# Transformer block: pooling mixer, dilated attention, squared-ReLU MLP, RMS norms

A Trainium2 kernel in Tile, and a series of changes to it. Each change is traced through the code, then its result is given.

One list, `order`, holds the weight loads of the input, output, up and down projections; each load of 8 KiB per partition is used in two steps, and a loop over steps splits weights ahead, issues `products` and runs follow-up work queued with `at`. Every operand of the projection, pool-mix, score and value products is kept as a high and a low F32R part, so that TensorE forms each of these products from three of the four part products in PSUM. Form A puts tokens on the output partitions with 512 columns per token tile, and form B puts features there, with the sums of the high and low activation parts side by side. ScalarE and VectorE evacuate the sums; the largest operands lie in pool `big`, whose tags `"setA"` and `"setB"` are reused from phase to phase. The norm factors are applied after the matmuls, and tile dependencies order writers, readers and slot reuse.

## The reference

~~~python
import jax, jax.numpy as jnp
from jax import lax
import numpy as np
D_MODEL = 2048
BATCH = 1
SEQ = 256
DEPTH = 1
MIX_WIDTH = D_MODEL
POOL_WIDTH = MIX_WIDTH // 2
POOL_WINDOWS = (2, 4, 8, 16)
POOL_GROUP = POOL_WIDTH // len(POOL_WINDOWS)
ATTN_WIDTH = MIX_WIDTH - POOL_WIDTH
HEAD_DIM = 128
N_HEADS = ATTN_WIDTH // HEAD_DIM
DILATED_PATTERNS = ((128, 1), (512, 4), (2048, 16))
MAX_WINDOW = max(w for w, _ in DILATED_PATTERNS)
Q_BLOCK = 128
IN_WIDTH = POOL_WIDTH + 3 * ATTN_WIDTH
D_FF = 4 * D_MODEL
NORM_EPS = 1e-6
kernel_name = "hybrid_pool_dilated_attn_block"
def rmsnorm(x, g):
    xf = x.astype(jnp.float32)
    y = xf * lax.rsqrt(jnp.mean(xf * xf, axis=-1, keepdims=True) + NORM_EPS)
    return (y * g.astype(jnp.float32)).astype(x.dtype)
def alibi_slopes():
    return 2.0 ** (-8.0 * jnp.arange(1, N_HEADS + 1, dtype=jnp.float32) / N_HEADS)
def pool_mixer(u, pool_w, pool_scale):
    B, S, _ = u.shape
    uf = u.astype(jnp.float32)
    cs = jnp.cumsum(uf, axis=1)
    pos = jnp.arange(1, S + 1, dtype=jnp.float32)[None, :, None]
    diffs = []
    for g, w in enumerate(POOL_WINDOWS):
        c = cs[..., g * POOL_GROUP:(g + 1) * POOL_GROUP]
        trailing = c - jnp.pad(c, ((0, 0), (w, 0), (0, 0)))[:, :S]
        mean = trailing / jnp.minimum(pos, float(w))
        diffs.append(mean - uf[..., g * POOL_GROUP:(g + 1) * POOL_GROUP])
    d = jnp.stack(diffs, axis=2).astype(u.dtype)
    y = jnp.einsum('bsgc,gcf->bsgf', d, pool_w).reshape(B, S, POOL_WIDTH)
    return y * pool_scale
def dilated_attention(q, k, v, slopes):
    B, S, H, Dh = q.shape
    scale = Dh ** -0.5
    kp = jnp.pad(k, ((0, 0), (MAX_WINDOW, 0), (0, 0), (0, 0)))
    vp = jnp.pad(v, ((0, 0), (MAX_WINDOW, 0), (0, 0), (0, 0)))
    qi = jnp.arange(Q_BLOCK)
    def block(b0):
        qb = lax.dynamic_slice_in_dim(q, b0, Q_BLOCK, axis=1).astype(jnp.float32) * scale
        kwin = lax.dynamic_slice_in_dim(kp, b0, Q_BLOCK + MAX_WINDOW, axis=1)
        vwin = lax.dynamic_slice_in_dim(vp, b0, Q_BLOCK + MAX_WINDOW, axis=1)
        ms, dens, nums = [], [], []
        for window, dil in DILATED_PATTERNS:
            dist = jnp.arange(window // dil + 1) * dil
            idx = qi[:, None] + MAX_WINDOW - dist[None, :]
            valid = (b0 + qi)[:, None] >= dist[None, :]
            kg = jnp.take(kwin, idx, axis=1).astype(jnp.float32)
            vg = jnp.take(vwin, idx, axis=1).astype(jnp.float32)
            s = jnp.einsum('bqhd,bqjhd->bqhj', qb, kg)
            s = s - slopes[:, None] * dist.astype(jnp.float32)[None, :]
            s = jnp.where(valid[None, :, None, :], s, -jnp.inf)
            m = jnp.max(s, axis=-1)
            p = jnp.exp(s - m[..., None])
            ms.append(m)
            dens.append(jnp.sum(p, axis=-1))
            nums.append(jnp.einsum('bqhj,bqjhd->bqhd', p, vg))
        m_all = jnp.stack(ms)
        w = jnp.exp(m_all - jnp.max(m_all, axis=0))
        den = jnp.sum(w * jnp.stack(dens), axis=0)
        num = jnp.sum(w[..., None] * jnp.stack(nums), axis=0)
        return num / den[..., None]
    starts = jnp.arange(S // Q_BLOCK) * Q_BLOCK
    out = lax.map(block, starts)
    return out.transpose(1, 0, 2, 3, 4).reshape(B, S, H * Dh).astype(q.dtype)
def setup_inputs(seed: int = 0) -> dict:
    key = jax.random.key(seed)
    ks = jax.random.split(key, 12)
    f32 = jnp.float32
    x = jax.random.normal(ks[0], (BATCH, SEQ, D_MODEL), f32)
    norm_mix_g = 1.0 + 0.05 * jax.random.normal(ks[1], (DEPTH, D_MODEL), f32)
    w_in = jax.random.normal(ks[2], (DEPTH, D_MODEL, IN_WIDTH), f32) * D_MODEL ** -0.5
    pool_w = jax.random.normal(ks[3], (DEPTH, len(POOL_WINDOWS), POOL_GROUP, POOL_GROUP), f32) * POOL_GROUP ** -0.5
    pool_scale = 1.0 + 0.1 * jax.random.normal(ks[4], (DEPTH, POOL_WIDTH), f32)
    pool_out_norm_g = 1.0 + 0.05 * jax.random.normal(ks[5], (DEPTH, POOL_WIDTH), f32)
    attn_out_norm_g = 1.0 + 0.05 * jax.random.normal(ks[6], (DEPTH, ATTN_WIDTH), f32)
    w_out = jax.random.normal(ks[7], (DEPTH, MIX_WIDTH, D_MODEL), f32) * MIX_WIDTH ** -0.5
    norm_mlp_g = 1.0 + 0.05 * jax.random.normal(ks[8], (DEPTH, D_MODEL), f32)
    w_up = jax.random.normal(ks[9], (DEPTH, D_MODEL, D_FF), f32) * D_MODEL ** -0.5
    w_down = jax.random.normal(ks[10], (DEPTH, D_FF, D_MODEL), f32) * D_FF ** -0.5
    norm_final_g = 1.0 + 0.05 * jax.random.normal(ks[11], (D_MODEL,), f32)
    return {"x": x, "norm_mix_g": norm_mix_g, "w_in": w_in, "pool_w": pool_w,
            "pool_scale": pool_scale, "pool_out_norm_g": pool_out_norm_g,
            "attn_out_norm_g": attn_out_norm_g, "w_out": w_out, "norm_mlp_g": norm_mlp_g,
            "w_up": w_up, "w_down": w_down, "norm_final_g": norm_final_g}
def reference(x, norm_mix_g, w_in, pool_w, pool_scale, pool_out_norm_g, attn_out_norm_g,
              w_out, norm_mlp_g, w_up, w_down, norm_final_g):
    B, S, _ = x.shape
    slopes = alibi_slopes()
    for l in range(DEPTH):
        h = rmsnorm(x, norm_mix_g[l])
        proj = h @ w_in[l]
        u = proj[..., :POOL_WIDTH]
        qkv = proj[..., POOL_WIDTH:].reshape(B, S, 3, N_HEADS, HEAD_DIM)
        y_pool = rmsnorm(pool_mixer(u, pool_w[l], pool_scale[l]), pool_out_norm_g[l])
        y_attn = rmsnorm(dilated_attention(qkv[:, :, 0], qkv[:, :, 1], qkv[:, :, 2], slopes),
                         attn_out_norm_g[l])
        x = x + jnp.concatenate([y_pool, y_attn], axis=-1) @ w_out[l]
        h = rmsnorm(x, norm_mlp_g[l])
        x = x + jnp.square(jax.nn.relu(h @ w_up[l])) @ w_down[l]
    return rmsnorm(x, norm_final_g)
_drawn_inputs = setup_inputs
def setup_inputs(seed=0):
    import zlib
    import numpy as np
    out = dict(_drawn_inputs(seed))
    spreads = {}
    factors = {}
    for name, (base, spread) in spreads.items():
        noise = np.random.default_rng([zlib.crc32(name.encode()), seed]).standard_normal(out[name].shape)
        drawn = base * np.exp(spread * noise) if base else spread * noise
        out[name] = __import__('jax').numpy.asarray(drawn.astype(out[name].dtype))
    for name, factor in factors.items():
        out[name] = (out[name] * factor).astype(out[name].dtype)
    return out
~~~

## The kernel

This version passes the check below.

~~~python
from contextlib import ExitStack
import concourse.bass as bass
import concourse.tile as tile
from concourse import mybir
from concourse._compat import with_exitstack
F32 = mybir.dt.float32
F32R = mybir.dt.float32r
AF = mybir.ActivationFunctionType
OP = mybir.AluOpType
AX = mybir.AxisListType
P = 128
S = 256
TT = S // P
D = 2048
KT = D // P
POOL = 1024
HD = 128
GROUPS = 4
GW = POOL // GROUPS
DFF = 8192
CA = 512
CB = 256
EPS = 1e-6
SCALE = HD ** -0.5
AHEAD = 4
RAW_AHEAD = 3
WARM = 18
@with_exitstack
def hybrid_block(ctx: ExitStack, tc: tile.TileContext, xT, x, w_v, w_qkp, w_out, w_up, w_down,
                 pool_w, pool_scale, g_mix, g_cat, g_mlp, g_final, ident_in, negdist_in, lncount_in, out):
    nc = tc.nc
    ctx.enter_context(tc.manual_schedule())
    const = ctx.enter_context(tc.tile_pool(name="const", bufs=1))
    big = ctx.enter_context(tc.tile_pool(name="big", bufs=1))
    wraw = ctx.enter_context(tc.tile_pool(name="wraw", bufs=RAW_AHEAD + 1))
    wsplit = ctx.enter_context(tc.tile_pool(name="wsplit", bufs=AHEAD + 1))
    work = ctx.enter_context(tc.tile_pool(name="work", bufs=2))
    small = ctx.enter_context(tc.tile_pool(name="small", bufs=2))
    ps_acc = ctx.enter_context(tc.tile_pool(name="ps_acc", bufs=2, space=bass.MemoryType.PSUM))
    ps_tp = ctx.enter_context(tc.tile_pool(name="ps_tp", bufs=2, space=bass.MemoryType.PSUM))
    ps_at = ctx.enter_context(tc.tile_pool(name="ps_at", bufs=1, space=bass.MemoryType.PSUM))
    st = {}
    warm = const.tile([P, 1], F32, name="warm")
    nc.vector.memset(warm, 1.0)
    nc.scalar.activation(warm, warm, AF.Sqrt)
    zeros = const.tile([P, 256], mybir.dt.bfloat16, name="zeros")
    nc.vector.memset(zeros, 0.0)
    idle = ps_tp.tile([P, 256], F32, name="tp")
    for _ in range(WARM):
        nc.tensor.matmul(idle, zeros[:, :P], zeros, start=True, stop=True)
    gmix = const.tile([P, KT], F32, name="gmix")
    nc.gpsimd.dma_start(gmix, g_mix)
    h_op = big.tile([P, KT, 2, S], F32R, name="h_op", tag="setA")
    xt = big.tile([P, KT, S], F32, name="xt", tag="setB")
    def put(op, kt, src, gain):
        nc.scalar.activation(op[:, kt, 0], src, AF.Copy, scale=gain)
        nc.vector.scalar_tensor_tensor(op[:, kt, 1], src, gain, op[:, kt, 0].bitcast(F32),
                                       op0=OP.mult, op1=OP.subtract)
    def rsqrt_mean(ssq, n, name):
        width = ssq.shape[-1]
        m = small.tile([P, width], F32, name=name + "_m", tag="rs_m%d" % width)
        nc.vector.tensor_scalar(m, ssq, 1.0 / n, EPS, op0=OP.mult, op1=OP.add)
        s = small.tile([P, width], F32, name=name + "_s", tag="rs_s%d" % width)
        nc.scalar.activation(s, m, AF.Sqrt)
        r0 = small.tile([P, width], F32, name=name + "_r0", tag="rs_r0%d" % width)
        nc.vector.reciprocal(r0, s)
        t = small.tile([P, width], F32, name=name + "_t", tag="rs_t%d" % width)
        nc.vector.tensor_tensor(t, r0, r0, op=OP.mult)
        nc.vector.tensor_tensor(t, t, m, op=OP.mult)
        nc.vector.tensor_scalar(t, t, -0.5, 1.5, op0=OP.mult, op1=OP.add)
        r = const.tile([P, width], F32, name=name)
        nc.vector.tensor_tensor(r, r0, t, op=OP.mult)
        return r
    order = []
    raws, splits, accs, tasks = {}, {}, {}, {}
    def load(t, pieces=1, of=None):
        if t >= len(order):
            return
        if t not in raws:
            raws[t] = wraw.tile([P, 2048], F32, name="raw")
        n = 2048 // pieces
        for i in of or range(pieces):
            c = slice(i * n, (i + 1) * n)
            nc.sync.dma_start(raws[t][:, c], order[t]["w"][:, c])
    def split(s, pieces=1, of=None, by_vector=False):
        t, half = divmod(s, 2)
        if t >= len(order):
            return
        src = raws[t][:, half * 1024:(half + 1) * 1024]
        if s not in splits:
            splits[s] = (wsplit.tile([P, 1024], F32R, name="w_hi"), wsplit.tile([P, 1024], F32R, name="w_lo"))
        hi, lo = splits[s]
        n = 1024 // pieces
        for i in of or range(pieces):
            c = slice(i * n, (i + 1) * n)
            if by_vector:
                nc.vector.tensor_copy(hi[:, c], src[:, c])
            else:
                nc.scalar.activation(hi[:, c], src[:, c], AF.Copy)
            nc.vector.tensor_tensor(lo[:, c], src[:, c], hi[:, c].bitcast(F32), op=OP.subtract)
    whole, halves = (slice(0, CA),), (slice(0, CA // 2), slice(CA // 2, CA))
    def cuts_of(key, tt):
        return halves if tt == 1 and key == order[-1]["key"] else whole
    def sums(key, tt, cut):
        if cut in halves:
            n = halves.index(cut)
            if ("end", n) not in st:
                st["end", n] = ps_at.tile([P, CA], F32, name="end", tag=("sc", "pv")[n])
            return st["end", n][:, cut]
        return accs[key][:, tt, cut]
    def products(s, tts=range(TT), only=None, drop=True):
        t, half = divmod(s, 2)
        o = order[t]
        if half == 0 and o["first"]:
            accs[o["key"]] = ps_acc.tile([P, 2, 512], F32, name="acc")
        acc = accs[o["key"]]
        op = o["operand"]()
        hi, lo = splits[s]
        if drop:
            del splits[s]
        kts = o["kts"]
        kts = kts[half * len(kts) // 2:(half + 1) * len(kts) // 2]
        for i, kt in enumerate(kts):
            first = o["first"] and half == 0 and i == 0
            last = o["last"] and half == 1 and i == len(kts) - 1
            if o["form"] == "A":
                for tt in tts:
                    q = slice(tt * P, (tt + 1) * P)
                    a_hi, a_lo = op[:, kt, 0, q], op[:, kt, 1, q]
                    for cut in only or cuts_of(o["key"], tt):
                        p = sums(o["key"], tt, cut)
                        c = slice(i * CA + cut.start, i * CA + cut.stop)
                        nc.tensor.matmul(p, a_hi, hi[:, c], start=first, stop=False)
                        nc.tensor.matmul(p, a_hi, lo[:, c], start=False, stop=False)
                        nc.tensor.matmul(p, a_lo, hi[:, c], start=False, stop=last)
            else:
                for b in range(2):
                    c = slice(i * CB + b * P, i * CB + (b + 1) * P)
                    nc.tensor.matmul(acc[:, b], hi[:, c], op[:, kt].rearrange("p a s -> p (a s)"),
                                     start=first, stop=False)
                    nc.tensor.matmul(acc[:, b, S:], lo[:, c], op[:, kt, 0], start=False, stop=last)
    def add_a(w, key, kqs, operand, end):
        for n, kq in enumerate(kqs):
            order.append(dict(form="A", w=w(kq), kts=[kq * 4 + i for i in range(4)], key=key, first=n == 0,
                              last=n == len(kqs) - 1, operand=operand, end=end if n == len(kqs) - 1 else None))
    def add_b(w, key, operand, end):
        for n in range(2):
            order.append(dict(form="B", w=w(n), kts=[n * 8 + i for i in range(8)], key=key, first=n == 0,
                              last=n == 1, operand=operand, end=end if n == 1 else None))
    def at(step, f, *a):
        tasks.setdefault(step, []).append((f, a))
    def joined(key):
        acc = accs.pop(key)
        cross = work.tile([P, 2, S], F32, name="cross", tag="cross")
        nc.scalar.activation(cross, acc[:, :, S:], AF.Copy)
        z = work.tile([P, 2, S], F32, name="z", tag="z")
        nc.vector.tensor_tensor(z, acc[:, :, :S], cross, op=OP.add)
        return z
    def square_x(n):
        t = xt[:, n * 4:n * 4 + 4]
        nc.scalar.activation(t, t, AF.Square)
        nc.gpsimd.tensor_tensor(t[:, :2], t[:, :2], t[:, 2:], op=OP.add)
        if n == 0:
            st["sq", "x"] = const.tile([P, S], F32, name="sq_x")
            nc.gpsimd.tensor_tensor(st["sq", "x"], t[:, 0], t[:, 1], op=OP.add)
        else:
            for i in range(2):
                nc.gpsimd.tensor_tensor(st["sq", "x"], st["sq", "x"], t[:, i], op=OP.add)
    def norm_x():
        square_sums("x", D)
        st["rq"] = const.tile([P, TT], F32, name="rq")
        nc.vector.tensor_scalar(st["rq"], st["r", "x"], SCALE, None, op0=OP.mult)
    def spread_rx():
        p = ps_tp.tile([P, S], F32, name="tp")
        for tt in range(TT):
            nc.tensor.transpose(p[:, tt * P:(tt + 1) * P], st["r", "x"][:, tt:tt + 1].to_broadcast([P, P]), ident)
        st["rrow"] = const.tile([P, S], F32, name="rrow")
        nc.vector.tensor_copy(st["rrow"], p)
    def scaled(key):
        z = joined(key)
        nc.vector.tensor_tensor(z, z, st["rrow"][:, None, :].to_broadcast([P, 2, S]), op=OP.mult)
        return z
    def evac_qk(step, key):
        z = scaled(key) if key[0] == "k" else joined(key)
        t = work.tile([P, 2, 2, S], F32R, name=key[0] + "T", tag=key[0] + "T", bufs=2 if key[0] == "q" else 1)
        st[key] = t
        nc.scalar.activation(t[:, :, 0], z, AF.Copy)
        nc.vector.tensor_tensor(t[:, :, 1], z, t[:, :, 0].bitcast(F32), op=OP.subtract)
        if key[0] == "k":
            for i in range(2):
                h = key[1] * 2 + i
                b = step + 3 + 4 * i
                at(b, scores, h)
                at(b + 4, turn_p, h)
                at(b + 7, weigh, h)
            if key[1] == 3:
                at(step + 17, square_sums, "attn", POOL)
    def evac_v(step, key):
        acc = accs.pop(key)
        t = big.tile([P, TT, 2, CA], F32R, name="v_parts", tag="v%d" % key[1])
        st[key] = t
        for tt in range(TT):
            r = st["r", "x"][:, tt:tt + 1]
            nc.scalar.activation(t[:, tt, 0], acc[:, tt], AF.Copy, scale=r)
            nc.vector.scalar_tensor_tensor(t[:, tt, 1], acc[:, tt], r, t[:, tt, 0].bitcast(F32),
                                           op0=OP.mult, op1=OP.subtract)
    def scores(h):
        q, k = st["q", h // 2][:, h % 2], st["k", h // 2][:, h % 2]
        bias = work.tile([P, 384], F32, name="bias", tag="bias", bufs=1)
        nc.vector.scalar_tensor_tensor(bias, negdist, 2.0 ** -(h + 1), lncount, op0=OP.mult, op1=OP.add)
        p = ps_at.tile([P, 384], F32, name="sc", tag="sc")
        for qs, n, c in ((slice(P, 2 * P), S, slice(0, S)), (slice(0, P), P, slice(S, S + P))):
            nc.tensor.matmul(p[:, c], q[:, 0, qs], k[:, 0, :n], start=True, stop=False)
            nc.tensor.matmul(p[:, c], q[:, 0, qs], k[:, 1, :n], start=False, stop=False)
            nc.tensor.matmul(p[:, c], q[:, 1, qs], k[:, 0, :n], start=False, stop=True)
        s = work.tile([P, 384], F32, name="s", tag="s", bufs=1)
        for tt, c in ((1, slice(0, S)), (0, slice(S, S + P))):
            nc.vector.scalar_tensor_tensor(s[:, c], p[:, c], st["rq"][:, tt:tt + 1], bias[:, c],
                                           op0=OP.mult, op1=OP.add)
        m = small.tile([P, TT], F32, name="m", tag="m")
        nc.vector.tensor_reduce(m[:, 1:2], s[:, :S], axis=AX.X, op=OP.max, negate=True)
        nc.vector.tensor_reduce(m[:, 0:1], s[:, S:], axis=AX.X, op=OP.max, negate=True)
        den = small.tile([P, TT], F32, name="den", tag="den")
        e = work.tile([P, 384], F32, name="e", tag="e")
        nc.scalar.activation(e[:, :S], s[:, :S], AF.Exp, bias=m[:, 1:2], accum_out=den[:, 1:2])
        nc.scalar.activation(e[:, S:], s[:, S:], AF.Exp, bias=m[:, 0:1], accum_out=den[:, 0:1])
        rden = small.tile([P, TT], F32, name="rden", tag="rden")
        nc.vector.reciprocal(rden, den)
        nc.vector.tensor_scalar(e[:, :S], e[:, :S], rden[:, 1:2], None, op0=OP.mult)
        nc.vector.tensor_scalar(e[:, S:], e[:, S:], rden[:, 0:1], None, op0=OP.mult)
        st["e", h] = e
    def turn_p(h):
        e = st.pop(("e", h))
        p = ps_tp.tile([P, 384], F32, name="tp")
        for to, of in ((0, 2), (1, 0), (2, 1)):
            nc.tensor.transpose(p[:, to * P:(to + 1) * P], e[:, of * P:(of + 1) * P], ident)
        eT = work.tile([P, 2, 384], F32R, name="eT", tag="eT", bufs=1)
        nc.scalar.activation(eT[:, 0], p, AF.Copy)
        nc.vector.tensor_tensor(eT[:, 1], p, eT[:, 0].bitcast(F32), op=OP.subtract)
        st["eT", h] = eT
    def weigh(h):
        eT = st.pop(("eT", h))
        v = st["v", h // 4]
        c = slice(h % 4 * HD, (h % 4 + 1) * HD)
        p = ps_at.tile([P, S], F32, name="pv", tag="pv")
        for kt, o, e in ((0, slice(0, S), slice(0, S)), (1, slice(P, S), slice(S, S + P))):
            nc.tensor.matmul(p[:, o], v[:, kt, 0, c], eT[:, 0, e], start=kt == 0, stop=False)
            nc.tensor.matmul(p[:, o], v[:, kt, 0, c], eT[:, 1, e], start=False, stop=False)
            nc.tensor.matmul(p[:, o], v[:, kt, 1, c], eT[:, 0, e], start=False, stop=kt == 1)
        put(y_op(), 8 + h, p, gcat[:, 8 + h:9 + h])
        squares("attn", p, 1.0, h == 0)
    def y_op():
        if "y" not in st:
            st["y"] = big.tile([P, KT, 2, S], F32R, name="y_op", tag="setB")
        return st["y"]
    def squares(name, src, scale, first):
        if first:
            st["sq", name] = const.tile([P, S], F32, name="sq_" + name)
            nc.scalar.activation(st["sq", name], src, AF.Square, scale=scale)
        else:
            t = work.tile([P, S], F32, name="sqt", tag="sqt", bufs=1)
            nc.scalar.activation(t, src, AF.Square, scale=scale)
            nc.gpsimd.tensor_tensor(st["sq", name], st["sq", name], t, op=OP.add)
    def square_sums(name, n):
        p = ps_tp.tile([P, TT], F32, name="tp")
        for tt in range(TT):
            nc.tensor.matmul(p[:, tt:tt + 1], st["sq", name][:, tt * P:(tt + 1) * P], ones, start=True, stop=True)
        st["r", name] = rsqrt_mean(p, n, "r_" + name)
    def evac_pool(step, key):
        g = key[1]
        a = u = scaled(key)
        w = 1
        for n in range(g + 1):
            b = work.tile([P, 2, S], F32, name="win", tag="cross")
            nc.vector.tensor_tensor(b[:, :, w:], a[:, :, w:], a[:, :, :S - w], op=OP.add)
            nc.vector.tensor_copy(b[:, :, :w], a[:, :, :w])
            a, w = b, 2 * w
        nc.vector.tensor_tensor(a[:, :, :w], a[:, :, :w], rpos[:, None, :w].to_broadcast([P, 2, w]), op=OP.mult)
        nc.vector.tensor_scalar(a[:, :, w:], a[:, :, w:], 1.0 / w, None, op0=OP.mult)
        nc.vector.tensor_tensor(a, a, u, op=OP.subtract)
        d = work.tile([P, 2, 2, S], F32R, name="d", tag="qT")
        def part():
            nc.scalar.activation(d[:, :, 0], a, AF.Copy)
            nc.vector.tensor_tensor(d[:, :, 1], a, d[:, :, 0].bitcast(F32), op=OP.subtract)
        at(step + 1, part)
        def mix():
            p = ps_at.tile([P, 2, S], F32, name="sc", tag="sc")
            for b in range(2):
                for k in range(2):
                    c = slice((g * 2 + k) * GW + b * P, (g * 2 + k) * GW + (b + 1) * P)
                    w_hi, w_lo = (part[:, c] for part in st["pw"])
                    nc.tensor.matmul(p[:, b], w_hi, d[:, k, 0], start=k == 0, stop=False)
                    nc.tensor.matmul(p[:, b], w_hi, d[:, k, 1], start=False, stop=False)
                    nc.tensor.matmul(p[:, b], w_lo, d[:, k, 0], start=False, stop=k == 1)
            for b in range(2):
                n = g * 2 + b
                put(y_op(), n, p[:, b], gpool[:, n:n + 1])
                squares("pool", p[:, b], psc[:, n:n + 1], n == 0)
        at(step + 6, mix)
        if g == GROUPS - 1:
            at(step + 10, square_sums, "pool", POOL)
    def h_operand():
        return h_op
    for kind, n in (("v", 0), ("q", 0), ("k", 0), ("p", 0), ("q", 1), ("k", 1), ("p", 1), ("v", 1),
                    ("p", 2), ("q", 2), ("k", 2), ("p", 3), ("q", 3), ("k", 3)):
        if kind == "v":
            add_a(lambda kq, n=n: w_v[n, kq], ("v", n), range(4), h_operand, evac_v)
        else:
            base, f = {"p": (0, evac_pool), "q": (4, evac_qk), "k": (8, evac_qk)}[kind]
            add_b(lambda i, n=base + n: w_qkp[n, i], (kind, n), h_operand, f)
    def load_rows():
        st["xr"] = [big.tile([P, D], F32, name="xr", tag="late%d" % tt) for tt in range(TT)]
        for tt in range(TT):
            nc.sync.dma_start(st["xr"][tt], x[tt * P:(tt + 1) * P, :])
    def evac_out(step, key):
        name, c = key
        acc = accs.pop(key)
        xr = st["xr"]
        cols = slice(c * CA, (c + 1) * CA)
        for tt in range(TT):
            nc.vector.scalar_tensor_tensor(xr[tt][:, cols], acc[:, tt], st["r", name][:, tt:tt + 1], xr[tt][:, cols],
                                           op0=OP.mult, op1=OP.add)
        if name == "pool":
            return
        if c == 0:
            st["x1"] = big.tile([P, KT, 2, S], F32R, name="x1_op", tag="setA")
        x1 = st["x1"]
        def turn(i):
            p = ps_tp.tile([P, 2, S], F32, name="tp")
            for b in range(2):
                k = c * 4 + 2 * i + b
                for tt in range(TT):
                    nc.tensor.transpose(p[:, b, tt * P:(tt + 1) * P], xr[tt][:, k * P:(k + 1) * P], ident)
            for b in range(2):
                k = c * 4 + 2 * i + b
                put(x1, k, p[:, b], gmlp[:, k:k + 1])
        at(step + 1, turn, 0)
        at(step + 1, turn, 1)
        for tt in range(TT):
            at(step + 2, row_squares, "ss1", tt, c, cols)
        if c == 3:
            at(step + 6, norm_x1)
    def row_squares(name, tt, n, cols):
        if name not in st:
            st[name] = const.tile([P, TT, 5], F32, name=name)
        junk = work.tile([P, CA], F32, name="junk", tag="cross")
        nc.scalar.activation(junk[:, :cols.stop - cols.start], st["xr"][tt][:, cols], AF.Square,
                             accum_out=st[name][:, tt, n:n + 1])
    def row_norm(name, tts, n):
        ss = small.tile([P, len(tts)], F32, name=name + "_t", tag="ssf%d" % len(tts))
        nc.vector.tensor_reduce(ss, st[name][:, tts.start:tts.stop, :n], axis=AX.X, op=OP.add)
        return rsqrt_mean(ss, D, "%s_r%d" % (name, tts.start))
    def norm_x1():
        r = row_norm("ss1", range(TT), 4)
        st["r1sq"] = const.tile([P, TT], F32, name="r1sq")
        nc.vector.tensor_tensor(st["r1sq"], r, r, op=OP.mult)
    n_in = 2 * len(order)
    for name, kqs in (("pool", (0, 1)), ("attn", (2, 3))):
        for c in range(4):
            add_a(lambda kq, c=c: w_out[c, kq], (name, c), kqs, y_op, evac_out)
    def evac_up(step, key):
        b, c = key[1:]
        if c == 0:
            st["act", b] = big.tile([P, KT, 2, S], F32R, name="act", tag="setB")
        act = st["act", b]
        z = joined(key)
        nc.vector.scalar_tensor_tensor(z, z, 0.0, z, op0=OP.max, op1=OP.mult)
        k = slice(2 * c, 2 * c + 2)
        nc.scalar.activation(act[:, k, 0], z, AF.Copy)
        nc.vector.tensor_tensor(act[:, k, 1], z, act[:, k, 0].bitcast(F32), op=OP.subtract)
    def evac_down(step, key):
        b, c = key[1:]
        acc = accs.pop(key)
        xr = st["xr"]
        cols = slice(c * CA, (c + 1) * CA)
        for tt in range(TT):
            nc.vector.scalar_tensor_tensor(xr[tt][:, cols], acc[:, tt], st["r1sq"][:, tt:tt + 1], xr[tt][:, cols],
                                           op0=OP.mult, op1=OP.add)
        if b == 3:
            for tt in range(TT):
                row_squares("ss2", tt, c, cols)
                nc.vector.tensor_tensor(xr[tt][:, cols], xr[tt][:, cols], st["gfin"][:, cols], op=OP.mult)
    for b in range(4):
        for c in range(8):
            add_b(lambda i, b=b, c=c: w_up[b * 8 + c, i], ("u", b, c), lambda: st["x1"], evac_up)
        for c in range(4):
            add_a(lambda kq, b=b, c=c: w_down[b, c, kq], ("d", b, c), range(4), lambda b=b: st["act", b], evac_down)
    def load_xT(k0, n):
        nc.sync.dma_start(xt[:, k0:k0 + n], xT[:, k0:k0 + n, :])
    def put_xT(k0, n):
        for k in range(k0, k0 + n):
            put(h_op, k, xt[:, k], gmix[:, k:k + 1])
    load_xT(0, 1)
    load(0, pieces=4, of=(0,))
    load_xT(1, 1)
    load(0, pieces=4, of=(1,))
    load_xT(2, 2)
    load(0, pieces=4, of=(2, 3))
    for t in (1, 2, 3):
        for half in range(2):
            load_xT(4 * t + 2 * half, 2)
            load(t, pieces=4, of=(2 * half, 2 * half + 1))
    split(0, pieces=2, of=(0,), by_vector=True)
    put_xT(0, 1)
    put_xT(1, 1)
    split(0, pieces=2, of=(1,))
    put_xT(2, 2)
    split(1, pieces=2)
    put_xT(4, 2)
    split(2, pieces=2)
    put_xT(6, 2)
    split(3, pieces=2)
    put_xT(8, 2)
    for i in range(3):
        at(i, put_xT, 10 + 2 * i, 2)
    for n in range(4):
        at(2 + n, square_x, n)
    at(9, norm_x)
    at(11, spread_rx)
    ident = const.tile([P, P], F32, name="ident")
    nc.gpsimd.dma_start(ident, ident_in)
    gcat = const.tile([P, KT], F32, name="gcat")
    nc.gpsimd.dma_start(gcat, g_cat)
    gmlp = const.tile([P, KT], F32, name="gmlp")
    nc.gpsimd.dma_start(gmlp, g_mlp)
    psc = const.tile([P, 8], F32, name="psc")
    nc.gpsimd.dma_start(psc, pool_scale)
    negdist = const.tile([P, 384], F32, name="negdist")
    lncount = const.tile([P, 384], F32, name="lncount")
    ones = const.tile([P, 1], F32, name="ones")
    nc.gpsimd.memset(ones, 1.0)
    rpos = const.tile([P, 16], F32, name="rpos")
    for n in range(16):
        nc.gpsimd.memset(rpos[:, n:n + 1], 1.0 / (n + 1))
    gpool = const.tile([P, 8], F32, name="gpool")
    nc.gpsimd.tensor_tensor(gpool, gcat[:, :8], psc, op=OP.mult)
    def load_bias():
        nc.sync.dma_start(negdist, negdist_in)
        nc.sync.dma_start(lncount, lncount_in)
    def load_pool_w():
        st["pw_raw"] = wraw.tile([P, 2048], F32, name="raw")
        nc.sync.dma_start(st["pw_raw"], pool_w)
    def split_pool_w(half):
        if half == 0:
            st["pw"] = (big.tile([P, 2048], F32R, name="pw_hi", tag="late0"),
                        big.tile([P, 2048], F32R, name="pw_lo", tag="late1"))
        c = slice(half * 1024, (half + 1) * 1024)
        hi, lo = (part[:, c] for part in st["pw"])
        nc.scalar.activation(hi, st["pw_raw"][:, c], AF.Copy)
        nc.vector.tensor_tensor(lo, st["pw_raw"][:, c], hi.bitcast(F32), op=OP.subtract)
    def load_final():
        st["gfin"] = big.tile([P, D], F32, name="gfin", tag="v0")
        nc.sync.dma_start(st["gfin"], g_final.to_broadcast([P, D]))
    def halve_final():
        nc.scalar.activation(st["gfin"], st["gfin"], AF.Copy, scale=-0.5)
    at(10, load_bias)
    at(11, load_pool_w)
    at(14, split_pool_w, 0)
    at(16, split_pool_w, 1)
    at(n_in, load_rows)
    at(n_in + 60, load_final)
    at(n_in + 68, halve_final)
    def finish(tt, cuts):
        xr = st["xr"][tt]
        ss = st["ss2"][:, tt]
        base = D - CA
        for n, cut in enumerate(cuts):
            cols = slice(base + cut.start, base + cut.stop)
            nc.vector.scalar_tensor_tensor(xr[:, cols], sums(order[-1]["key"], tt, cut), st["r1sq"][:, tt:tt + 1],
                                           xr[:, cols], op0=OP.mult, op1=OP.add)
            row_squares("ss2", tt, 3 + n, cols)
            if n == len(cuts) - 2:
                nc.vector.tensor_tensor(ss[:, 2:3], ss[:, 2:3], ss[:, 3:4], op=OP.add)
        last = ss[:, 2 + len(cuts):3 + len(cuts)]
        m = small.tile([P, 1], F32, name="m_end", tag="m_end")
        nc.vector.tensor_scalar(m, last, ss[:, 2:3], 1.0 / D, op0=OP.add, op1=OP.mult)
        s = small.tile([P, 1], F32, name="s_end", tag="s_end")
        nc.scalar.activation(s, m, AF.Sqrt)
        r0 = small.tile([P, 1], F32, name="r0_end", tag="r0_end")
        nc.vector.reciprocal(r0, s)
        t = small.tile([P, 1], F32, name="t_end", tag="t_end")
        nc.vector.scalar_tensor_tensor(t, r0, r0, m, op0=OP.mult, op1=OP.mult)
        r = small.tile([P, 1], F32, name="r_end", tag="r_end")
        nc.vector.scalar_tensor_tensor(r, t, -3.0, r0, op0=OP.add, op1=OP.mult)
        for n, (c0, c1) in enumerate(((0, 256), (256, 768), (768, 1280), (1280, 1536), (1536, 2048))):
            cols = slice(c0, c1)
            if c0 >= base:
                nc.vector.scalar_tensor_tensor(xr[:, cols], xr[:, cols], r, st["gfin"][:, cols],
                                               op0=OP.mult, op1=OP.mult)
            elif n % 2:
                nc.scalar.activation(xr[:, cols], xr[:, cols], AF.Copy, scale=r)
            else:
                nc.vector.tensor_scalar(xr[:, cols], xr[:, cols], r, None, op0=OP.mult)
            nc.sync.dma_start(out[tt * P:(tt + 1) * P, cols], xr[:, cols])
    def sum_early():
        ss = st["ss2"]
        nc.vector.tensor_tensor(ss[:, :, 2:3], ss[:, :, 2:3], ss[:, :, 1:2], op=OP.add)
        nc.vector.scalar_tensor_tensor(ss[:, :, 2:3], ss[:, :, 0:1], D * EPS, ss[:, :, 2:3], op0=OP.add, op1=OP.add)
    n_steps = 2 * len(order)
    at(n_steps - 6, sum_early)
    tail = 4
    for s in range(n_steps - tail):
        split(s + AHEAD, pieces=2 if s < 4 else 1)
        if s % 2 == 0:
            load(s // 2 + RAW_AHEAD + 1)
        products(s)
        t, half = divmod(s, 2)
        if half == 1 and order[t]["end"]:
            if t == 3:
                at(s + 3, order[t]["end"], s, order[t]["key"])
            else:
                order[t]["end"](s, order[t]["key"])
        for f, a in tasks.pop(s, ()):
            f(*a)
    assert not tasks
    for s in range(n_steps - tail, n_steps):
        products(s, tts=(0,), drop=False)
    finish(0, whole)
    for cut in halves:
        for s in range(n_steps - tail, n_steps):
            products(s, tts=(1,), only=(cut,), drop=False)
    finish(1, halves)
def kernel(x, norm_mix_g, w_in, pool_w, pool_scale, pool_out_norm_g, attn_out_norm_g, w_out, norm_mlp_g,
           w_up, w_down, norm_final_g):
    import numpy as np
    import concourse.bacc as bacc
    from concourse.bass_utils import run_bass_kernel_spmd
    def tiles(w, k, c):
        rows, cols = w.shape
        return np.ascontiguousarray(
            w.reshape(rows // D, KT // k, k, P, cols // c, c).transpose(0, 4, 1, 3, 2, 5)
        ).reshape(rows // D, cols // c, KT // k, P, k * c)
    def columns(g):
        return np.ascontiguousarray(g.reshape(-1, P).T)
    i = np.arange(P)[:, None]
    dist = np.concatenate([P + i - np.arange(S)[None], i - np.arange(P)[None]], axis=1)
    count = (dist <= 128) * 1 + (dist % 4 == 0) + (dist % 16 == 0)
    count = np.where(dist >= 0, count, 0)
    lncount = np.where(count > 0, np.log(np.maximum(count, 1)), -1e30).astype(np.float32)
    x2 = np.asarray(x).reshape(S, D)
    w_in2 = np.asarray(w_in)[0]
    arrays = {
        "xT": np.ascontiguousarray(x2.T.reshape(KT, P, S).transpose(1, 0, 2)),
        "x": np.ascontiguousarray(x2),
        "w_v": tiles(w_in2[:, 3072:], 4, CA)[0],
        "w_qkp": tiles(w_in2[:, :3072], 8, CB)[0],
        "w_out": tiles(np.asarray(w_out)[0], 4, CA)[0],
        "w_up": tiles(np.asarray(w_up)[0], 8, CB)[0],
        "w_down": tiles(np.asarray(w_down)[0], 4, CA),
        "pool_w": np.ascontiguousarray(
            np.asarray(pool_w)[0].reshape(GROUPS, 2, P, GW).transpose(2, 0, 1, 3)).reshape(P, GROUPS * 2 * GW),
        "pool_scale": columns(np.asarray(pool_scale)[0]),
        "g_mix": columns(np.asarray(norm_mix_g)[0]),
        "g_cat": columns(np.concatenate([np.asarray(pool_out_norm_g)[0], np.asarray(attn_out_norm_g)[0]])),
        "g_mlp": columns(np.asarray(norm_mlp_g)[0]),
        "g_final": np.ascontiguousarray(np.asarray(norm_final_g).reshape(1, D)),
        "ident_in": np.eye(P, dtype=np.float32),
        "negdist_in": (-dist).astype(np.float32),
        "lncount_in": lncount,
    }
    nc = bacc.Bacc("TRN2", target_bir_lowering=False, num_devices=1)
    args = {n: nc.dram_tensor(n + "_dram", a.shape, mybir.dt.from_np(a.dtype), kind="ExternalInput").ap()
            for n, a in arrays.items()}
    out = nc.dram_tensor("out_dram", (S, D), F32, kind="ExternalOutput").ap()
    with tile.TileContext(nc) as tc:
        hybrid_block(tc, out=out, **args)
    r = run_bass_kernel_spmd(nc, [{n + "_dram": a for n, a in arrays.items()}], core_ids=[0])
    return r.results[0]["out_dram"].reshape(1, S, D)
~~~

## The check

Each version is built for the chip and then run in the instruction-level simulator with its race detector on. The run must end, and the outputs must be finite and agree with the reference within bounds. A version can fail by a data race (a PSUM bank conflict among them), a semaphore race, a deadlock, NaN or inf, wrong values, a read of memory that it has not written, or a refusal by the build. The simulator fills memory that was never written with NaN and refuses most reads of bytes that still belong to an earlier tile. Tile gives a tile its slot at its first write; tiles of one tag take their slots in the order in which the code first writes them, while other ready work may be reordered; a deadlock over slots is found when the kernel is built.

## Change 1, to the kernel above

~~~diff
--- before.py
+++ after.py
@@ -363,11 +363,23 @@
         if c == 0:
             st["act", b] = big.tile([P, KT, 2, S], F32R, name="act", tag="setB")
         act = st["act", b]
-        z = joined(key)
-        nc.vector.scalar_tensor_tensor(z, z, 0.0, z, op0=OP.max, op1=OP.mult)
-        k = slice(2 * c, 2 * c + 2)
-        nc.scalar.activation(act[:, k, 0], z, AF.Copy)
-        nc.vector.tensor_tensor(act[:, k, 1], z, act[:, k, 0].bitcast(F32), op=OP.subtract)
+        acc = accs.pop(key)
+        y = work.tile([P, TT, CA], F32, name="y", tag="y")
+        for tt in range(TT):
+            nc.scalar.activation(y[:, tt], acc[:, tt], AF.Relu)
+        def turn(i):
+            p = ps_tp.tile([P, 2, S], F32, name="tp")
+            for j in range(2):
+                for tt in range(TT):
+                    cols = slice((2 * i + j) * P, (2 * i + j + 1) * P)
+                    nc.tensor.transpose(p[:, j, tt * P:(tt + 1) * P], y[:, tt, cols], ident)
+            z = work.tile([P, 2, S], F32, name="z", tag="z")
+            nc.scalar.activation(z, p, AF.Square)
+            k = slice(4 * c + 2 * i, 4 * c + 2 * i + 2)
+            nc.scalar.activation(act[:, k, 0], z, AF.Copy)
+            nc.vector.tensor_tensor(act[:, k, 1], z, act[:, k, 0].bitcast(F32), op=OP.subtract)
+        at(step + 1, turn, 0)
+        at(step + 2, turn, 1)
     def evac_down(step, key):
         b, c = key[1:]
         acc = accs.pop(key)
@@ -381,8 +393,8 @@
                 row_squares("ss2", tt, c, cols)
                 nc.vector.tensor_tensor(xr[tt][:, cols], xr[tt][:, cols], st["gfin"][:, cols], op=OP.mult)
     for b in range(4):
-        for c in range(8):
-            add_b(lambda i, b=b, c=c: w_up[b * 8 + c, i], ("u", b, c), lambda: st["x1"], evac_up)
+        for c in range(4):
+            add_a(lambda kq, b=b, c=c: w_up[b * 4 + c, kq], ("u", b, c), range(4), lambda: st["x1"], evac_up)
         for c in range(4):
             add_a(lambda kq, b=b, c=c: w_down[b, c, kq], ("d", b, c), range(4), lambda b=b: st["act", b], evac_down)
     def load_xT(k0, n):
@@ -545,7 +557,7 @@
         "w_v": tiles(w_in2[:, 3072:], 4, CA)[0],
         "w_qkp": tiles(w_in2[:, :3072], 8, CB)[0],
         "w_out": tiles(np.asarray(w_out)[0], 4, CA)[0],
-        "w_up": tiles(np.asarray(w_up)[0], 8, CB)[0],
+        "w_up": tiles(np.asarray(w_up)[0], 4, CA)[0],
         "w_down": tiles(np.asarray(w_down)[0], 4, CA),
         "pool_w": np.ascontiguousarray(
             np.asarray(pool_w)[0].reshape(GROUPS, 2, P, GW).transpose(2, 0, 1, 3)).reshape(P, GROUPS * 2 * GW),
~~~

The change computes the up projection token-major with `add_a`, applies Relu into a new `work` tile `y` with its own tag, then transposes and squares it into `act`. Two things are to be checked: whether the two buffers of tag `"y"` fit in SBUF beside every other pool, and whether `turn` fills each slice of `act` before the down `products` read it.

`work` is opened with `bufs=2`. Without the new tag it takes, per partition, 4 KiB each for `"cross"` and `"z"`, 8 for `"qT"`, 4 for the single `"kT"`, 3 each for `"e"` and `"eT"`, 1.5 each for `"bias"` and `"s"`, and 1 for `"sqt"`: 30 KiB. A tile `y` is 2 × 512 × 4 bytes, 4 KiB, and tag `"y"` has two buffers, so `work` asks for 38 KiB.

Four pools are opened earlier. `big` holds 32 KiB each for `"setA"` and `"setB"` and 8 each for `"v0"`, `"v1"`, `"late0"` and `"late1"`: 96. `wraw` takes 4 × 8 = 32 and `wsplit` 5 × 2 × 4 = 40. That is 168 of the roughly 208 KiB that the Trainium skill's page "SBUF — State Buffer" calls usable. `const` takes nearly 9 more, 3 of them `negdist` and `lncount`, so fewer than 32 KiB remain.

The order in `act` holds: for `c` = 3, `turn` writes slices 12 to 15 one and two steps after the block, and `products` reaches slice 12 seven steps after it. Pool `work` cannot be placed.

Verdict: the build refuses it.

Result: the version was refused by the build.

~~~text
ValueError: Not enough space for pool "work" with 38 kb per partition, max_allocated=0 in MemoryType.SB. There was 31.15625 kb per partition left
  Pool allocated at kernel.py:37
  line 578, in kernel: hybrid_block(tc, out=out, **args)
~~~

## Change 2, to the kernel above

~~~diff
--- before.py
+++ after.py
@@ -363,11 +363,23 @@
         if c == 0:
             st["act", b] = big.tile([P, KT, 2, S], F32R, name="act", tag="setB")
         act = st["act", b]
-        z = joined(key)
-        nc.vector.scalar_tensor_tensor(z, z, 0.0, z, op0=OP.max, op1=OP.mult)
-        k = slice(2 * c, 2 * c + 2)
-        nc.scalar.activation(act[:, k, 0], z, AF.Copy)
-        nc.vector.tensor_tensor(act[:, k, 1], z, act[:, k, 0].bitcast(F32), op=OP.subtract)
+        acc = accs.pop(key)
+        y = work.tile([P, TT, CA], F32, name="y", tag="qT")
+        for tt in range(TT):
+            nc.scalar.activation(y[:, tt], acc[:, tt], AF.Relu)
+        def turn(i):
+            p = ps_tp.tile([P, 2, S], F32, name="tp")
+            for j in range(2):
+                for tt in range(TT):
+                    cols = slice((2 * i + j) * P, (2 * i + j + 1) * P)
+                    nc.tensor.transpose(p[:, j, tt * P:(tt + 1) * P], y[:, tt, cols], ident)
+            z = work.tile([P, 2, S], F32, name="z", tag="z")
+            nc.scalar.activation(z, p, AF.Square)
+            k = slice(4 * c + 2 * i, 4 * c + 2 * i + 2)
+            nc.scalar.activation(act[:, k, 0], z, AF.Copy)
+            nc.vector.tensor_tensor(act[:, k, 1], z, act[:, k, 0].bitcast(F32), op=OP.subtract)
+        at(step + 1, turn, 0)
+        at(step + 2, turn, 1)
     def evac_down(step, key):
         b, c = key[1:]
         acc = accs.pop(key)
@@ -381,8 +393,8 @@
                 row_squares("ss2", tt, c, cols)
                 nc.vector.tensor_tensor(xr[tt][:, cols], xr[tt][:, cols], st["gfin"][:, cols], op=OP.mult)
     for b in range(4):
-        for c in range(8):
-            add_b(lambda i, b=b, c=c: w_up[b * 8 + c, i], ("u", b, c), lambda: st["x1"], evac_up)
+        for c in range(4):
+            add_a(lambda kq, b=b, c=c: w_up[b * 4 + c, kq], ("u", b, c), range(4), lambda: st["x1"], evac_up)
         for c in range(4):
             add_a(lambda kq, b=b, c=c: w_down[b, c, kq], ("d", b, c), range(4), lambda b=b: st["act", b], evac_down)
     def load_xT(k0, n):
@@ -545,7 +557,7 @@
         "w_v": tiles(w_in2[:, 3072:], 4, CA)[0],
         "w_qkp": tiles(w_in2[:, :3072], 8, CB)[0],
         "w_out": tiles(np.asarray(w_out)[0], 4, CA)[0],
-        "w_up": tiles(np.asarray(w_up)[0], 8, CB)[0],
+        "w_up": tiles(np.asarray(w_up)[0], 4, CA)[0],
         "w_down": tiles(np.asarray(w_down)[0], 4, CA),
         "pool_w": np.ascontiguousarray(
             np.asarray(pool_w)[0].reshape(GROUPS, 2, P, GW).transpose(2, 0, 1, 3)).reshape(P, GROUPS * 2 * GW),
~~~

The change computes the up projection token-major with `add_a`, applies Relu into a `work` tile `y` under tag `"qT"`, then transposes and squares it into `act`. Two things are to be checked: whether each `y` gets a `"qT"` slot whose earlier tile has had its last read, and whether `turn` fills each slice of `act` before the down `products` read it.

`y` is 2 × 512 × 4 bytes, 4 KiB, the size of the `"qT"` tiles already there, so `work` does not grow. The input projection has 32 loads, steps 0 to 63, and the output projection fills steps 64 to 95. The last two earlier `"qT"` tiles are `d` of group 3, written at step 56 and read by `mix` at 61, and the last `q`, written at 59 and read by `scores` of head 7 at step 70. The first up block ends at step 103, so both slots are free. Later `y` tiles come at least eight steps apart and are read one and two steps after their write, so each finds its slot read out.

`turn` puts column tile `2 * i + j` of block `c` into slice `4 * c + 2 * i + j`; four blocks cover slices 0 to 15. Square after Relu gives the reference's function. For `b` = 0, block 3 ends at step 127 and writes slices 12 to 15 at steps 128 and 129. The down `products` read slices 12 and 13 at step 134, 14 and 15 at 135. Each read follows its write.

Verdict: it passes the check.

Result: the version passed the check.

## Change 3, to the kernel above

~~~diff
--- before.py
+++ after.py
@@ -381,8 +381,8 @@
                 row_squares("ss2", tt, c, cols)
                 nc.vector.tensor_tensor(xr[tt][:, cols], xr[tt][:, cols], st["gfin"][:, cols], op=OP.mult)
     for b in range(4):
-        for c in range(8):
-            add_b(lambda i, b=b, c=c: w_up[b * 8 + c, i], ("u", b, c), lambda: st["x1"], evac_up)
+        for c in range(4):
+            add_a(lambda kq, b=b, c=c: w_up[b * 4 + c, kq], ("u", b, c), range(4), lambda: st["x1"], evac_up)
         for c in range(4):
             add_a(lambda kq, b=b, c=c: w_down[b, c, kq], ("d", b, c), range(4), lambda b=b: st["act", b], evac_down)
     def load_xT(k0, n):
@@ -545,7 +545,7 @@
         "w_v": tiles(w_in2[:, 3072:], 4, CA)[0],
         "w_qkp": tiles(w_in2[:, :3072], 8, CB)[0],
         "w_out": tiles(np.asarray(w_out)[0], 4, CA)[0],
-        "w_up": tiles(np.asarray(w_up)[0], 8, CB)[0],
+        "w_up": tiles(np.asarray(w_up)[0], 4, CA)[0],
         "w_down": tiles(np.asarray(w_down)[0], 4, CA),
         "pool_w": np.ascontiguousarray(
             np.asarray(pool_w)[0].reshape(GROUPS, 2, P, GW).transpose(2, 0, 1, 3)).reshape(P, GROUPS * 2 * GW),
~~~

The change queues the up projection as four `add_a` blocks of 512 columns per `b`, retiles `w_up` to match, and keeps `evac_up` as it was. Two things are to be checked: whether the halves of `acc` that `joined` adds are partial sums of the same elements, and whether `evac_up` writes every slice of `act` that the down `products` read.

In form B, `acc[:, b]` holds the high-part product in its first 256 columns, and its columns from `S` on collect the cross terms of the same elements, so `joined` may add the two. In form A, `p = sums(o["key"], tt, cut)` spans 512 different output columns of one token tile. `joined` then adds column n to column n + 256, and tokens sit on partitions where `act` needs features. These are wrong numbers, but they are finite and are compared only at the end.

`evac_up` still writes `k = slice(2 * c, 2 * c + 2)`. With `c` now running from 0 to 3, it fills slices 0 to 7 of the 16 in `act`. The down blocks are unchanged: `kq` = 2 and 3 name slices 8 to 15. Up for `b` = 0 fills steps 96 to 127, and at step 132 `products` reads slice 8, which nothing has written for this tile.

`act` has tag `"setB"`, whose previous tile is `y_op`; `weigh` wrote that tile's slices 8 to 15. Those bytes still belong to `y_op`, so the read is refused there, before any output is compared.

Verdict: it reads memory that it has not written, or goes out of bounds.

Result: the version read memory that it had not written, or went out of bounds.

~~~text
RuntimeError: Attempt to read data for sbuf tensor act_2994 (id: 453) accessed memory that's potentially conflicting with
  - y_op_905 (line 254, id: 135)
~~~
